# A change to a kernel

A Trainium2 kernel in Tile for eight cores. Each change is traced through the code before it is run; then its result is given, and at the end why.

## The inputs

From the reference program:

~~~python
D_MODEL = 1024
BATCH = 1
SEQ = 256
DEPTH = 2
N_MEM = 256
EPS = 1e-6
NEG = -1e30
NSA_HEAD_DIM = 64
NSA_HEADS = (D_MODEL // 2) // NSA_HEAD_DIM
NSA_KV_GROUPS = 2
NSA_Q_WIDTH = NSA_HEADS * NSA_HEAD_DIM
NSA_KV_WIDTH = NSA_KV_GROUPS * NSA_HEAD_DIM
L_CMP = 32
D_CMP = 16
CMP_HIDDEN = 2 * NSA_HEAD_DIM
L_SLC = 64
N_SLC_SEL = 16
WINDOW = 512
Q_BLOCK = 128
FORCE_BONUS = 1.0e3
SGU_WIDTH = D_MODEL // 4
SGU_GROUPS = 4
SGU_CHUNK = 128
POOL_WIDTH = D_MODEL // 4
POOL_WINDOWS = (2, 4, 8, 16)
N_BRANCH = 3
IN_SPLITS = (NSA_Q_WIDTH, 6 * NSA_KV_WIDTH, 3 * NSA_HEADS, 2 * SGU_WIDTH, POOL_WIDTH, N_BRANCH * D_MODEL)
IN_WIDTH = NSA_Q_WIDTH + 6 * NSA_KV_WIDTH + 3 * NSA_HEADS + 2 * SGU_WIDTH + POOL_WIDTH + N_BRANCH * D_MODEL
XA_HEADS = 4
XA_HEAD_DIM = 128
XA_WIDTH = XA_HEADS * XA_HEAD_DIM
PEER_HEADS = 8
PEER_KEYS = 128
PEER_EXPERTS = PEER_KEYS * PEER_KEYS
PEER_QDIM = 128
PEER_TOPK = 16
PEER_BLOCK = 128
kernel_name = "hybrid_nsa_sgu_pool_peer_block"
~~~

The reference program's inputs, by name, type and shape, before any split over the cores:

~~~text
x: bfloat16 [1, 256, 1024]
mem: bfloat16 [1, 256, 1024]
mix_norm: bfloat16 [2, 1024]
w_in: bfloat16 [2, 1024, 5144]
nsa_q_norm: bfloat16 [2, 64]
nsa_k_norm: bfloat16 [2, 3, 64]
cmp_pe: bfloat16 [2, 2, 32, 64]
cmp_w1: bfloat16 [2, 2, 32, 64, 128]
cmp_w2: bfloat16 [2, 2, 128, 64]
sgu_ln_g: bfloat16 [2, 256]
sgu_ln_b: bfloat16 [2, 256]
sgu_w: bfloat16 [2, 4, 128, 128]
sgu_b: bfloat16 [2, 4, 128]
pool_w: bfloat16 [2, 4, 64, 64]
pool_scale: bfloat16 [2, 256]
lift_a: bfloat16 [2, 512, 1024]
lift_b: bfloat16 [2, 256, 1024]
lift_c: bfloat16 [2, 256, 1024]
w_out: bfloat16 [2, 1024, 1024]
xa_norm: bfloat16 [2, 1024]
mem_norm: bfloat16 [2, 1024]
xa_wq: bfloat16 [2, 1024, 512]
xa_wk: bfloat16 [2, 1024, 512]
xa_wv: bfloat16 [2, 1024, 512]
xa_q_norm: bfloat16 [2, 128]
xa_k_norm: bfloat16 [2, 128]
xa_wo: bfloat16 [2, 512, 1024]
ffn_norm: bfloat16 [2, 1024]
peer_wq: bfloat16 [2, 1024, 1024]
peer_keys1: bfloat16 [2, 128, 64]
peer_keys2: bfloat16 [2, 128, 64]
peer_u: bfloat16 [2, 16384, 1024]
peer_v: bfloat16 [2, 16384, 1024]
~~~

## The kernel

This version passes the check below. Parts that the changes do not touch are left out, as marked.

~~~python
from concourse import bass, mybir
from concourse.kernels.custom_comms.mesh import (
    tile_mesh_allgather_device,
    tile_mesh_alltoall_device,
)
BF = mybir.dt.bfloat16
F16 = mybir.dt.float16
F32 = mybir.dt.float32
U32 = mybir.dt.uint32
A = mybir.ActivationFunctionType
O = mybir.AluOpType
AX = mybir.AxisListType.X
# ... lines 13 to 20 left out
def bc(ap, axis, n):
    ap = ap.unsqueeze(axis)
    shape = list(ap.shape)
    shape[axis] = n
    return ap.to_broadcast(shape)
def kernel(tc, ins, outs):
    nc = tc.nc
    V, S, P, T, Y = nc.vector, nc.scalar, nc.gpsimd, nc.tensor, nc.sync
    pids = {}
    def pid_of(eng):
        if id(eng) not in pids:
            pids[id(eng)] = eng.partition_id()
        return pids[id(eng)]
    with tc.sbuf_pool(name="const", bufs=1) as cp, tc.sbuf_pool(name="wts", bufs=1) as wp, \
            tc.sbuf_pool(name="act", bufs=1) as ap, tc.sbuf_pool(name="wk", bufs=2) as kp, \
            tc.psum_pool(name="ps", bufs=1) as pp:
        def ps(shape, dt=F32, tag="a", bufs=None):
            return pp.tile(shape, dt, name="ps_" + tag, tag=tag, bufs=bufs or {"a": 3, "tr": 2, "s": 3}[tag])
# ... lines 39 to 41 left out
        S.dma_start(out=xn[:, 1, :], in_=xsrc[:, 1, :])
        rowsm = cp.tile([16, 128], BF, name="rowsm")
        S.dma_start(out=rowsm[:], in_=ins["mix_norm"].rearrange("l (k p) -> (l k) p", p=128))
        S.preload_act_table_set(LNEXP)
        W = {}
        def load_win(l):
            big = wp.tile([128, 16384], BF, name="bigA", tag="A32")
            W["bigA"] = big
            w = big[:, 0:11808].rearrange("p (k c) -> p k c", k=8)
            src = ins["w_in"][l].rearrange("(k p) c -> p k c", p=128)
            def ld(eng, o, n, col):
                eng.dma_start(out=w[:, :, o:o + n], in_=src[:, :, bass.ds(col, n)])
# ... lines 54 to 72 stand in the diff
        def load_merge(l):
            w = W["in"]
            r = pid_of(Y)
            src = ins["w_in"][l].rearrange("(k p) c -> p k c", p=128)
            for n in range(3):
                Y.dma_start(out=w[:, :, 1092 + 128 * n:1220 + 128 * n], in_=src[:, :, bass.ds(r * 128 + (2072 + 1024 * n), 128)])
# ... lines 79 to 84 stand in the diff
        P.dma_start(out=rows[64:66, :], in_=ins["xa_q_norm"][:, :])
        P.dma_start(out=rows[66:68, :], in_=ins["xa_k_norm"][:, :])
        S.dma_start(out=rows[68:70, 0:64], in_=ins["nsa_q_norm"][:, :])
        S.dma_start(out=rows[68:70, 64:128], in_=ins["nsa_q_norm"][:, :])
        S.dma_start(out=rows[70:72, :], in_=ins["nsa_k_norm"][:, 1:3, :].rearrange("l a d -> l (a d)"))
        P.dma_start(out=rows[72:74, 0:64], in_=ins["nsa_k_norm"][:, 0, :])
        rq = pid_of(P)
        P.dma_start(out=rows[74:76, 64:128], in_=ins["pool_scale"][:, bass.ds((rq // 2) * 64, 64)])
        for l in range(2):
            for c in range(2):
# ... lines 95 to 105 stand in the diff
        V.memset(mneg[:], 0.0)
        P.affine_select(out=mneg[:], in_=mneg[:], pattern=[[-1, 128]], compare_op=O.is_ge, fill=NEG, base=0, channel_multiplier=1)
        cneg = cp.tile([128, 2, 15], BF, name="cneg")
        V.memset(cneg[:], 0.0)
        P.affine_select(out=cneg[:], in_=cneg[:], pattern=[[128, 2], [-16, 15]], compare_op=O.is_ge, fill=NEG, base=-31, channel_multiplier=1)
        cmask = cp.tile([128, 2, 15], F32, name="cmask")
        V.memset(cmask[:], 1.0)
        P.affine_select(out=cmask[:], in_=cmask[:], pattern=[[128, 2], [-16, 15]], compare_op=O.is_ge, fill=0.0, base=-31, channel_multiplier=1)
        ones = cp.tile([128, 128], F32, name="ones")
        V.memset(ones[:], 1.0)
        onesb = cp.tile([1, 64], BF, name="onesb")
        V.memset(onesb[:], 1.0)
        bones = cp.tile([128, 128], F32, name="bones")
# ... lines 119 to 136 left out
        V.tensor_reduce(out=mblk[:], in_=idf[:].rearrange("p (h t) -> p h t", h=4), axis=AX, op=O.add)
# ... lines 138 to 146 left out
        V.reciprocal(icnt[:], icnt[:])
        def rstd_from(out, in_, n):
            S.activation(out=out, in_=in_, func=A.Ln, bias=eps[0:out.shape[0], 0:1], scale=1.0 / n)
            S.activation(out=out, in_=out, func=A.Exp, scale=-0.5)
        H = ap.tile([128, 8, 2, 256], F16, name="H0", tag="H")
        s0 = wp.tile([128, 4096], F32, name="s0", tag="pq")
# ... lines 153 to 170 stand in the diff
        V.tensor_copy(colsm[:], pt[:])
        onesB = cp.tile([128, 128], BF, name="onesB")
# ... lines 173 to 193 stand in the diff
                              mybir.DependencyInfo(mybir.DependencyClass.NoSync, mybir.DependencyReason.DATA), reason="order")
        def split(hi, lo, src, tmp_src=None):
            V.tensor_copy(hi, src)
            if lo is not None:
                V.tensor_tensor(lo, src, hi, O.subtract)
        def gelu(out, src_ps, shape, tag):
            p, n = shape
            t = kp.tile([128, 320], F32, name="g_t", tag="g_t")[0:p, 0:n]
            S.activation(out=t, in_=src_ps, func=A.Square)
            V.scalar_tensor_tensor(t, t, 1.0 / C_GELU, src_ps, O.add, O.mult)
            V.tensor_scalar(t, t, -25.0 / C_GELU, None, O.max)
            S.activation(out=t, in_=t, func=A.Exp, scale=-S_GELU * C_GELU)
            S.activation(out=t, in_=t, func=A.Ln, bias=one1[0:p, 0:1])
            S.activation(out=t, in_=t, func=A.Exp, scale=-1.0)
            V.tensor_tensor(out, src_ps, t, O.mult)
        def norm_T(x, gain, hi, lo):
            d = F32 if lo is not None else BF
            sq = kp.tile([128, 8, 32], d, name="n_sq", tag="n_sq", bufs=1)
# ... lines 212 to 215 left out
            for k in range(8):
                T.matmul(p[:], lhsT=(ones if lo is not None else onesB)[:], rhs=sq[:, k, :], start=k == 0, stop=k == 7)
            r = kp.tile([128, 32], F32, name="n_r", tag="n_r")
            rstd_from(r[:], p[:], 1024)
            if lo is None:
                V.tensor_tensor(hi, xg[:], bc(r[:], 1, 8), O.mult)
# ... lines 222 to 234 stand in the diff
            for c in range(2):
                w1 = ins["cmp_w1"][l, c]
                for b in range(2):
                    Y.dma_start(out=cw[64 * b:64 * b + 64, c], in_=w1[16 * b:16 * b + 16].rearrange("a d e -> d a e"))
            W["cmp1"] = cw
            c2 = wp.tile([128, 2, 64], BF, name="cmp2", tag="cmp2")
            Y.dma_start(out=c2[:], in_=ins["cmp_w2"][l].rearrange("c e d -> e c d"))
            W["cmp2"] = c2
            sw = wp.tile([128, 128], BF, name="sguw", tag="sguw")
            Y.dma_start(out=sw[:], in_=ins["sgu_w"][l, bass.ds(r // 2, 1), :, :].rearrange("a t s -> (a t) s"))
            W["sguw"] = sw
            sb = wp.tile([1, 128], BF, name="sgub", tag="sgub")
# ... lines 247 to 260 left out
        def load_b(l):
            big = wp.tile([128, 16384], BF, name="bigB", tag="B32")
# ... lines 263 to 269 left out
        def load_c(l):
            t = wp.tile([128, 8, 1024], BF, name="pq", tag="pq")
            Y.dma_start(out=t[:], in_=ins["peer_wq"][l].rearrange("(k p) c -> p k c", p=128))
            W["pq"] = t
            kn = wp.tile([128, 128], BF, name="pkn", tag="pkn")
            Y.dma_start(out=kn[:, 0:64], in_=ins["peer_keys1"][l])
            Y.dma_start(out=kn[:, 64:128], in_=ins["peer_keys2"][l])
            W["pkn"] = kn
# ... lines 278 to 284 left out
        def mem_prep():
            mn = memT["mn"]
            S.activation(out=junk, in_=mn[:], func=A.Square, accum_out=st[:, 2:3])
            rstd_from(st[:, 3:4], st[:, 2:3], 1024)
            mh = s0[:, 3072:4096]
            V.tensor_scalar(mh, mn[:], st[:, 3:4], None, O.mult)
            m = ap.tile([128, 8, 128], F32, name="memT")
            for k in range(0, 8, 2):
                p = ps([128, 256], tag="tr")
                for j in range(2):
                    T.transpose(p[:, j * 128:j * 128 + 128], mh[:, (k + j) * 128:(k + j + 1) * 128], idf[:])
                V.tensor_copy(m[:, k:k + 2, :], p[:].rearrange("p (a b) -> p a b", a=2))
            memT["m"] = m
        def kv_load(l):
            r = pid_of(Y)
            wkv = ap.tile([128, 2, 8, 128], BF, name="wkv", tag="h4" if l else "x4")
            memT[l] = wkv
            for i, nm in enumerate(("xa_wk", "xa_wv")):
                Y.dma_start(out=wkv[:, i], in_=ins[nm][l].rearrange("(k p) c -> p k c", p=128)[:, :, bass.ds((r // 2) * 128, 128)])
        def kv_prep(l):
            np_ = 2 if l == 0 else 1
            DT = F32 if l == 0 else F16
            wkv = memT[l]
            m = memT["m"]
            mh = ap.tile([128, 8, 2, 128], F16, name="mhT", tag="PO")
            for k in range(8):
                V.tensor_scalar(mh[:, k, 0, :], m[:, k, :], col(G_MEM + 8 * l + k), None, O.mult)
                if np_ == 2:
                    V.scalar_tensor_tensor(mh[:, k, 1, :], m[:, k, :], col(G_MEM + 8 * l + k), mh[:, k, 0, :], O.mult, O.subtract)
            pk = ps([128, 128], tag="s")
            pv = ps([128, 128], tag="s")
            n = 8 * np_
            for i in range(n):
                k, j = divmod(i, np_)
                T.matmul(pk[:], lhsT=wkv[:, 0, k, :], rhs=mh[:, k, j, :], start=i == 0, stop=i == n - 1)
            for i in range(n):
                k, j = divmod(i, np_)
                T.matmul(pv[:], lhsT=mh[:, k, j, :], rhs=wkv[:, 1, k, :], start=i == 0, stop=i == n - 1)
            kv = ap.tile([128, 2, 128], DT, name="kvp", tag="kvp")
            V.tensor_copy(kv[:, 1, :], pv[:])
            sq = kp.tile([128, 128], F32, name="kv_sq", tag="kv_sq", bufs=1)
            S.activation(out=sq[:], in_=pk[:], func=A.Square)
            p2 = ps([128, 128], tag="s")
            T.matmul(p2[:], lhsT=ones[:], rhs=sq[:], start=True, stop=True)
            rs = kp.tile([128, 128], F32, name="kv_r", tag="kv_r", bufs=1)
            rstd_from(rs[:], p2[:], 128)
            V.scalar_tensor_tensor(kv[:, 0, :], pk[:], col(66 + l), rs[:], O.mult, O.mult)
            kvr = ap.tile([128, 8, 2, 128], DT, name="kvr", tag="kvr1" if l else "kvr")
            tile_mesh_allgather_device(tc, kvr[:].rearrange("p r a b -> p r (a b)"), kv[:].rearrange("p a b -> p (a b)"),
# ... lines 334 to 343 stand in the diff
                    p = ps([128, 8, 128], BF, tag="tr")
                    for k in range(8):
# ... lines 346 to 352 stand in the diff
            for a in range(0, 16, 4):
                Y.dma_start(out=vt[:, a:a + 4, :], in_=ins["peer_v"][l, a * 128:(a + 4) * 128, :].rearrange("(a p) d -> p a d", p=128))
            UT["vt"] = vt
        def layer(l, H, X, Hr=None):
            np_ = 2 if l == 0 else 1
            DT, ident, SQ, BON, ON = (F32, idf, F32, bones, ones) if l == 0 else (F16, idh, BF, bonesB, onesB)
            w = W["in"]
            rv = pid_of(V)
            def hmm(out, lhsT, hsrc=None):
                n = 8 * np_
                for i in range(n):
                    k, j = divmod(i, np_)
                    if hsrc is None:
                        rhs = H[:, k, j, :] if l == 0 else Hr[:, :, k, :]
                    else:
                        rhs = hsrc[:, k, j, :]
                    T.matmul(out, lhsT=lhsT(k), rhs=rhs, start=i == 0, stop=i == n - 1)
            def hmm_nat(out, hsrc, lo, hi, rhs):
                n = 8 * np_
                for i in range(n):
                    k, j = divmod(i, np_)
                    T.matmul(out, lhsT=hsrc[:, k, j, lo:hi], rhs=rhs(k), start=i == 0, stop=i == n - 1)
            def headnorm(pz, gain, name):
                sq = kp.tile([128, 256], SQ, name="h_sq", tag="h_sq", bufs=1)
                S.activation(out=sq[:], in_=pz[:], func=A.Square)
                p2 = ps([128, 256], tag="s")
                T.matmul(p2[:], lhsT=BON[:], rhs=sq[:], start=True, stop=True)
                r = kp.tile([128, 256], F32, name="h_r", tag="h_r", bufs=1)
                rstd_from(r[:], p2[:], 64)
# ... lines 382 to 399 stand in the diff
                for b in range(2):
                    sl = slice(64 * b, 64 * b + 64)
                    src = raw[sl, 16 * b:16 * b + 240].rearrange("p (n a) -> p a n", a=16)
# ... lines 403 to 499 stand in the diff
            gelu(vg[:], pv[:], (128, 320), "v")
            bs = kp.tile([128, 6], F32, name="bs", tag="bs")
            V.bn_stats(out=bs[:], in_=vg[:, 0:256])
# ... lines 503 to 505 left out
            rstd_from(rl[:], mv[:, 1:2], 1)
            vn = kp.tile([128, 64], F32, name="vn", tag="vn")
            V.tensor_scalar(vn[:], vg[:, 256:320], mv[:, 0:1], rl[:, 0:1], O.subtract, O.mult)
            V.tensor_tensor(vn[:], vn[:], W["sgugb"][:, 0, :], O.mult)
# ... lines 510 to 530 stand in the diff
            wsum = ap.tile([128, 5, 256], F32, name="wsum", tag="scr12")
            V.tensor_copy(wsum[hi, 4, :], pp_[hi, :])
            prev = wsum[:, 4, :]
# ... lines 534 to 540 left out
            ws_ = wsum[hi, bass.ds(rv // 2, 1), :].rearrange("p a b -> p (a b)")
            V.tensor_scalar(dsel[hi], ws_, iwin[hi, bass.ds(rv // 2, 1)], None, O.mult)
            V.tensor_tensor(dsel[hi, 0:16], wsum[hi, bass.ds(rv // 2, 1), 0:16].rearrange("p a b -> p (a b)"),
                            icnt[hi, bass.ds(rv // 2, 1), :].rearrange("p a b -> p (a b)"), O.mult)
# ... lines 545 to 571 stand in the diff
            pl = ps([128, 256], tag="a")
            for r in range(8):
                for j in range(np_):
                    T.matmul(pl[:], lhsT=la[0:64, r, :], rhs=OA[0:64, r, j, 0:256], start=r + j == 0, stop=r == 7 and j == np_ - 1)
            V.tensor_tensor(ms[:], pl[:], G3[:, 0, :], O.mult)
# ... lines 577 to 588 left out
            V.tensor_tensor(mt[:], pl[:], G3[:, 2, :], O.mult)
            V.tensor_tensor(ms[:], ms[:], mt[:], O.add)
            MP = ap.tile([128, 8, np_, 32], F16, name="MP", tag="MP")
            m3 = ms[:].rearrange("p (r t) -> p r t", r=8)
            split(MP[:, :, 0, :], MP[:, :, 1, :] if np_ == 2 else None, m3)
# ... lines 594 to 599 stand in the diff
                for dc in range(8):
                    for i in range(n):
                        k, j = divmod(i, np_)
                        T.matmul(po[:, dc, :], lhsT=wt[:, k, dc * 128:dc * 128 + 128], rhs=src(k, j), start=i == 0, stop=i == n - 1)
                V.tensor_tensor(X[:], X[:], po[:], O.add)
# ... lines 605 to 610 stand in the diff
                for i in range(n):
                    k, j = divmod(i, np_)
                    T.matmul(pq[:, h, :], lhsT=W["xq"][:, k, h * 128:h * 128 + 128], rhs=hx[:, j, k, :], start=i == 0, stop=i == n - 1)
            sq = kp.tile([128, 128], SQ, name="xq_sq", tag="kv_sq", bufs=1)
            S.activation(out=sq[:], in_=pq[:].rearrange("p a b -> p (a b)"), func=A.Square)
            p2 = ps([128, 128], tag="s")
            T.matmul(p2[:], lhsT=ON[:], rhs=sq[:], start=True, stop=True)
            rx = kp.tile([128, 128], F32, name="xq_r", tag="kv_r", bufs=1)
# ... lines 619 to 624 stand in the diff
                for m in range(2):
                    T.matmul(pS[32 * h:32 * h + 32, m * 128:m * 128 + 128], lhsT=xq[:, 32 * h:32 * h + 32], rhs=kvr[:, 2 * h + m, 0, :],
# ... lines 627 to 641 stand in the diff
                    T.matmul(po[:, h, :], lhsT=kvr[:, 2 * h + a, 1, :], rhs=xpt[:, a, h * 32:h * 32 + 32], start=a == 0, stop=a == 1)
# ... lines 643 to 655 stand in the diff
                for i in range(n):
                    k, j = divmod(i, np_)
                    T.matmul(pq[:, h, :], lhsT=W["pq"][:, k, h * 128:h * 128 + 128], rhs=hf[:, j, k, :], start=i == 0, stop=i == n - 1)
            q = kp.tile([128, 256], DT, name="rq", tag="rq", bufs=1)
            V.tensor_copy(q[:], pq[:].rearrange("p a b -> p (a b)"))
            pt = ps([128, 128], BF, tag="tr")
# ... lines 662 to 664 left out
            S12 = ap.tile([128, 2, 2, 128], F32, name="S12", tag="S12")
            for b in range(2):
                p_ = ps([128, 2, 128], tag="s")
                sl = slice(64 * b, 64 * b + 64)
# ... lines 669 to 671 left out
            V12 = kp.tile([128, 2, 2, 16], F32, name="V12", tag="V12")
            I12 = kp.tile([128, 2, 2, 16], U32, name="I12", tag="I12")
            def top16(vals, idxs, data, tmp):
                V.max(out=vals[:, 0:8], in_=data)
                V.max_index(out=idxs[:, 0:8], in_max=vals[:, 0:8], in_values=data)
                V.match_replace(out=tmp, in_to_replace=vals[:, 0:8], in_values=data, imm_value=-3e38)
                V.max(out=vals[:, 8:16], in_=tmp)
# ... lines 679 to 686 stand in the diff
            ci = kp.tile([128, 2, 16], U32, name="ci", tag="ci")
            for hh in range(2):
                cand = kp.tile([128, 16, 16], F32, name="cand", tag="cand", bufs=1)
                V.tensor_tensor(cand[:], bc(V12[:, hh, 0, :], 2, 16), bc(V12[:, hh, 1, :], 1, 16), O.add)
                tmp = kp.tile([128, 256], F32, name="tk2", tag="tk2", bufs=1)
                top16(cv[:, hh], ci[:, hh], cand[:].rearrange("p a b -> p (a b)"), tmp[:])
# ... lines 693 to 716 left out
            for hh in range(2):
                pr = ps([128, 3, 32], tag="s")
                sl = slice(64 * hh, 64 * hh + 64)
# ... lines 720 to 723 left out
            for t4 in range(0, 32, 4):
                pg = ps([128, 4, 128], tag="s")
# ... lines 726 to 735 left out
            ut, vt = UT["ut"], UT["vt"]
# ... lines 737 to 757 left out
            for dc in range(8):
                pv = ps([128, 256], tag="a")
# ... lines 760 to 771 left out
            V.tensor_tensor(X[:], X[:], pf[:].rearrange("p (k t) -> p k t", k=8), O.add)
        load_a(0)
        load_merge(0)
# ... lines 775 to 781 stand in the diff
        H1r = ap.tile([128, 8, 8, 32], F16, name="H1r", tag="PO")
        tile_mesh_allgather_device(tc, H1r[:].rearrange("p r k t -> p r (k t)"), hm[:].rearrange("p k t -> p (k t)"),
                                   "R p f -> S p R f", replica_groups=GROUPS)
        H1 = ap.tile([128, 8, 1, 256], F16, name="H1", tag="H")
# ... lines 786 to 797 left out
        big = wp.tile([128, 16384], BF, name="bigY", tag="A32")
# ... lines 799 to 801 left out
~~~

## The check

Each version is built for the chip and then run in the instruction-level simulator with its race detector on. The run must end, and the outputs must be finite and agree with the reference within bounds. A version can fail by a data race, a semaphore race, a deadlock, NaN or inf, wrong values, a read of memory that it has not written, or a refusal by the build. The simulator fills memory that was never written with NaN and refuses most reads of bytes that still belong to an earlier tile. Tile gives a tile its slot at its first write; tiles of one tag take their slots in the order in which the code first writes them, while other ready work may be reordered; a deadlock over slots is found when the kernel is built.

## Change 1, to the kernel above

~~~diff
--- before.py
+++ after.py
@@ -54,19 +54,19 @@
             r = pid_of(Y)
             g, q2 = r // 4, r // 2
             ld(Y, 0, 64, r * 64)
-            V.tensor_copy(w[:, :, 64:128], w[:, :, 0:64])
+            P.tensor_copy(w[:, :, 64:128], w[:, :, 0:64])
             ld(Y, 384, 64, g * 64 + (512 + 256))
             ld(Y, 448, 64, g * 64 + (512 + 512))
             ld(Y, 128, 64, g * 64 + 512)
-            V.tensor_copy(w[:, :, 192:256], w[:, :, 128:192])
+            P.tensor_copy(w[:, :, 192:256], w[:, :, 128:192])
             ld(Y, 256, 64, g * 64 + (512 + 128))
-            V.tensor_copy(w[:, :, 320:384], w[:, :, 256:320])
+            P.tensor_copy(w[:, :, 320:384], w[:, :, 256:320])
             ld(Y, 512, 64, g * 64 + (512 + 384))
             ld(Y, 576, 64, g * 64 + (512 + 640))
             ld(Y, 640, 3, r * 3 + 1280)
             ld(Y, 644, 256, 1304 + 256)
-            rv = pid_of(V)
-            V.tensor_copy(w[:, :, 900:964], w[:, :, bass.ds((rv // 2) * 64 + 644, 64)])
+            rp = pid_of(P)
+            P.tensor_copy(w[:, :, 900:964], w[:, :, bass.ds((rp // 2) * 64 + 644, 64)])
             ld(Y, 964, 64, q2 * 64 + 1304)
             ld(Y, 1028, 64, q2 * 64 + 1816)
             W["in"] = w
@@ -79,6 +79,11 @@
         load_win(0)
         rows = cp.tile([128, 128], BF, name="rows")
         rows2 = cp.tile([64, 128], BF, name="rows2")
+        idf = cp.tile([128, 128], F32, name="idf")
+        P.memset(idf[:], 1.0)
+        P.affine_select(out=idf[:], in_=idf[:], pattern=[[-1, 128]], compare_op=O.is_equal, fill=0.0, base=0, channel_multiplier=1)
+        idb = cp.tile([128, 128], BF, name="idb")
+        V.tensor_copy(idb[:], idf[:])
         V.memset(rows[:], 0.0)
         for i, nm in ((1, "xa_norm"), (2, "mem_norm"), (3, "ffn_norm")):
             P.dma_start(out=rows[16 * i:16 * i + 16, :], in_=ins[nm].rearrange("l (k p) -> (l k) p", p=128))
@@ -95,11 +100,6 @@
                 i = (l * 2 + c) * 16
                 P.dma_start(out=rows2[i:i + 16, :].rearrange("a (b d) -> a b d", b=2),
                             in_=ins["cmp_pe"][l, c].rearrange("(b a) d -> a b d", b=2))
-        idf = cp.tile([128, 128], F32, name="idf")
-        V.memset(idf[:], 1.0)
-        P.affine_select(out=idf[:], in_=idf[:], pattern=[[-1, 128]], compare_op=O.is_equal, fill=0.0, base=0, channel_multiplier=1)
-        idb = cp.tile([128, 128], BF, name="idb")
-        V.tensor_copy(idb[:], idf[:])
         idh = cp.tile([128, 128], F16, name="idh")
         V.tensor_copy(idh[:], idf[:])
         mneg = cp.tile([128, 128], BF, name="mneg")
@@ -153,18 +153,21 @@
         hn = s0[:, 0:2048].rearrange("p (a d) -> p a d", a=2)
         st = cp.tile([128, 4], F32, name="st")
         junk = s0[:, 2048:3072]
-        def x0_stage():
+        def x0_stage(after):
             for a in range(2):
                 S.activation(out=junk, in_=xn[:, a, :], func=A.Square, accum_out=st[:, a:a + 1])
             rstd_from(st[:, 0:2], st[:, 0:2], 1024)
             for a in range(2):
                 V.tensor_scalar(hn[:, a, :], xn[:, a, :], st[:, a:a + 1], None, O.mult)
-            for k in range(8):
-                p = ps([128, 256], tag="tr")
-                for a in range(2):
-                    T.transpose(p[:, a * 128:a * 128 + 128], hn[:, a, k * 128:k * 128 + 128], idf[:])
-                S.activation(out=H[:, k, 0, :], in_=p[:], func=A.Copy, scale=colsm[:, k:k + 1])
-                V.scalar_tensor_tensor(H[:, k, 1, :], p[:], colsm[:, k:k + 1], H[:, k, 0, :], O.mult, O.subtract)
+            for k in range(10):
+                if k < 8:
+                    p = ps([128, 256], tag="tr" if k % 2 else "s")
+                    for a in range(2):
+                        T.transpose(p[:, a * 128:a * 128 + 128], hn[:, a, k * 128:k * 128 + 128], idf[:])
+                    S.activation(out=H[:, k, 0, :], in_=p[:], func=A.Copy, scale=colsm[:, k:k + 1])
+                    V.scalar_tensor_tensor(H[:, k, 1, :], p[:], colsm[:, k:k + 1], H[:, k, 0, :], O.mult, O.subtract)
+                if k >= 2:
+                    after(k - 2)
         colsm = cp.tile([128, 16], F32, name="colsm")
         pt = ps([128, 16], BF, tag="tr")
         T.transpose(pt[:], rowsm[:], idb[0:16, 0:16])
@@ -173,21 +176,29 @@
         P.tensor_copy(onesB[:], ones[:])
         bonesB = cp.tile([128, 128], BF, name="bonesB")
         P.tensor_copy(bonesB[:], bones[:])
-        x0_stage()
         cols = cp.tile([128, 128], F32, name="cols")
         cols2 = cp.tile([128, 64], F32, name="cols2")
-        pt = ps([128, 128], BF, tag="tr")
-        T.transpose(pt[:], rows[:], idb[:])
-        V.tensor_copy(cols[:], pt[:])
-        pt = ps([128, 64], BF, tag="tr")
-        T.transpose(pt[:], rows2[:], idb[0:64, 0:64])
-        V.tensor_copy(cols2[:], pt[:])
+        qg = cp.tile([128, 4], F32, name="qg")
         G_MIX, G_XA, G_MEM, G_FFN = 0, 16, 32, 48
         def col(i):
             return cols[:, i:i + 1]
-        qg = cp.tile([128, 4], F32, name="qg")
-        V.tensor_scalar(qg[:, 0:2], cols[:, 68:70], 0.125, None, O.mult)
-        V.tensor_scalar(qg[:, 2:4], cols[:, 64:66], 128 ** -0.5, None, O.mult)
+        xo = ap.tile([32, 1024], BF, name="xo")
+        P.dma_start(out=xo[:], in_=ins["x"][0, bass.ds(rq * 32, 32), :])
+        X = ap.tile([128, 8, 32], F32, name="X")
+        def late_cols():
+            pt = ps([128, 128], BF, tag="tr")
+            T.transpose(pt[:], rows[:], idb[:])
+            V.tensor_copy(cols[:], pt[:])
+            pt = ps([128, 64], BF, tag="tr")
+            T.transpose(pt[:], rows2[:], idb[0:64, 0:64])
+            V.tensor_copy(cols2[:], pt[:])
+            V.tensor_scalar(qg[:, 0:2], cols[:, 68:70], 0.125, None, O.mult)
+            V.tensor_scalar(qg[:, 2:4], cols[:, 64:66], 128 ** -0.5, None, O.mult)
+        def x_own():
+            p = ps([128, 8, 32], BF, tag="tr")
+            for k in range(8):
+                T.transpose(p[:, k, :], xo[:, k * 128:k * 128 + 128], idb[0:32, 0:32])
+            V.tensor_copy(X[:], p[:])
         pre = {}
         def pin(ins_, after):
             tc.add_manual_dep(ins_.ins, after.ins.name,
@@ -222,13 +233,6 @@
             else:
                 V.tensor_tensor(xg[:], xg[:], bc(r[:], 1, 8), O.mult)
                 split(hi, lo, xg[:])
-        xo = ap.tile([32, 1024], BF, name="xo")
-        P.dma_start(out=xo[:], in_=ins["x"][0, bass.ds(rq * 32, 32), :])
-        X = ap.tile([128, 8, 32], F32, name="X")
-        p = ps([128, 8, 32], BF, tag="tr")
-        for k in range(8):
-            T.transpose(p[:, k, :], xo[:, k * 128:k * 128 + 128], idb[0:32, 0:32])
-        V.tensor_copy(X[:], p[:])
         def load_a(l):
             r = pid_of(Y)
             cw = W["bigA"][:, 12288:16384].rearrange("p (c a e) -> p c a e", c=2, a=16)
@@ -334,10 +338,12 @@
                                        "R p f -> S p R f", replica_groups=GROUPS)
             KVR[l] = kvr
         UT = {}
-        def load_u(l):
+        def u_alloc(l):
             big = wp.tile([128, 16384], BF, name="bigU", tag="A32")
-            ut = big[:].rearrange("p (a k e) -> p a k e", a=16, k=8)
-            for a in range(0, 16, 2):
+            UT["ut"] = big[:].rearrange("p (a k e) -> p a k e", a=16, k=8)
+        def u_block(l, b):
+            ut = UT["ut"]
+            for a in range(2 * b, 2 * b + 2, 2):
                 un = kp.tile([128, 2, 1024], BF, name="un", tag="un", bufs=2)
                 Y.dma_start(out=un[:], in_=ins["peer_u"][l, a * 128:(a + 2) * 128, :].rearrange("(a p) d -> p a d", p=128))
                 for j in range(2):
@@ -346,7 +352,6 @@
                         T.transpose(p[:, k, :], un[:, j, k * 128:(k + 1) * 128], idb[:])
                     V.tensor_copy(ut[:, a + j, 0:4], p[:, 0:4])
                     S.activation(out=ut[:, a + j, 4:8], in_=p[:, 4:8], func=A.Copy)
-            UT["ut"] = ut
         def load_v(l):
             big = wp.tile([128, 16384], BF, name="bigV", tag="B32")
             vt = big[:].rearrange("p (a d) -> p a d", a=16)
@@ -382,18 +387,40 @@
                 o = ap.tile([128, 256], DT, name=name, tag=name)
                 V.scalar_tensor_tensor(o[:], pz[:], gain, r[:], O.mult, O.mult)
                 return o
+            ms_ = tc.manual_schedule(engines={mybir.EngineType.PE})
+            ms_.__enter__()
             pq = ps([128, 256], tag="a")
-            hmm(pq[:], lambda k: w[:, k, 0:128])
+            pk = ps([128, 256], tag="a")
+            prs = [ps([128, 256], tag="a"), ps([128, 256], tag="s")]
+            def first(k):
+                for t, o in ((pq, 0), (pk, 384), (prs[0], 128), (prs[1], 256)):
+                    for j in range(np_):
+                        T.matmul(t[:], lhsT=w[:, k, o:o + 128], rhs=H[:, k, j, :] if l == 0 else Hr[:, :, k, :],
+                                 start=k + j == 0, stop=k == 7 and j == np_ - 1)
+            if l == 0:
+                x0_stage(first)
+                late_cols()
+            else:
+                for k in range(8):
+                    first(k)
+            OP = ap.tile([128, np_, 384], F16, name="OP", tag="OP")
+            P.memset(OP[64:128, :, 256:384], 0.0)
+            Hc = ap.tile([128, 8, np_, 128], F16, name="Hc", tag="h4")
+            V.tensor_copy(Hc[:], H[:, :, 0:np_, bass.ds((rv % 2) * 128, 128)])
+            vsw = ap.tile([128, 2, 2, 64], DT, name="vsw", tag="vsw")
+            gat = ap.tile([128, 2, 3], F32, name="gat", tag="gat")
+            def nat_v(a):
+                pv = ps([128, 131], tag="a")
+                hmm_nat(pv[:], H, a * 128, a * 128 + 128, lambda k: w[:, k, 512:643])
+                V.tensor_copy(vsw[:, a], pv[:, 0:128].rearrange("p (a b) -> p a b", a=2))
+                V.tensor_scalar(gat[:, a, :], pv[:, 128:131], -80.0, None, O.max)
+            nat_v(0)
             qn = headnorm(pq, qg[:, l:l + 1], "qn")
-            pk = ps([128, 256], tag="a")
-            hmm(pk[:], lambda k: w[:, k, 384:512])
             kn = headnorm(pk, col(70 + l), "kn")
             Xc = []
             for c in range(2):
-                pr = ps([128, 256], tag="a")
-                hmm(pr[:], lambda k: w[:, k, 128 + 128 * c:256 + 128 * c])
                 raw = kp.tile([128, 256], F32, name="raw", tag="raw", bufs=1)
-                S.activation(out=raw[:], in_=pr[:], func=A.Copy)
+                S.activation(out=raw[:], in_=prs[c][:], func=A.Copy)
                 xc = ap.tile([128, np_, 16, 15], F16, name=f"xc{c}", tag=f"xc{c}")
                 xf = kp.tile([128, 16, 15], F32, name="xf", tag="xf", bufs=1)
                 pe = cols2[:, (l * 2 + c) * 16:(l * 2 + c) * 16 + 16]
@@ -403,97 +430,10 @@
                     V.tensor_tensor(xf[sl], src, bc(pe[sl], 2, 15), O.add)
                 split(xc[:, 0], xc[:, 1] if np_ == 2 else None, xf[:])
                 Xc.append(xc)
-            vsw = ap.tile([128, 2, 2, 64], DT, name="vsw", tag="vsw")
-            gat = ap.tile([128, 2, 3], F32, name="gat", tag="gat")
-            for a in range(2):
-                pv = ps([128, 131], tag="a")
-                hmm_nat(pv[:], H, a * 128, a * 128 + 128, lambda k: w[:, k, 512:643])
-                V.tensor_copy(vsw[:, a], pv[:, 0:128].rearrange("p (a b) -> p a b", a=2))
-                V.tensor_scalar(gat[:, a, :], pv[:, 128:131], -80.0, None, O.max)
+            nat_v(1)
             S.activation(out=gat[:], in_=gat[:], func=A.Exp, scale=-1.0)
             V.tensor_scalar(gat[:], gat[:], 1.0, None, O.add)
             V.reciprocal(gat[:], gat[:])
-            Hc = ap.tile([128, 8, np_, 128], F16, name="Hc", tag="h4")
-            V.tensor_copy(Hc[:], H[:, :, 0:np_, bass.ds((rv % 2) * 128, 128)])
-            hid = []
-            for c in range(2):
-                ph = ps([128, 15], tag="s")
-                n = 16 * np_
-                for i in range(n):
-                    a, j = divmod(i, np_)
-                    T.matmul(ph[:], lhsT=W["cmp1"][:, c, a, :], rhs=Xc[c][:, j, a, :], start=i == 0, stop=i == n - 1)
-                hg = kp.tile([128, 15], F32, name="hg", tag="hg")
-                gelu(hg[:], ph[:], (128, 15), "c")
-                hd = kp.tile([128, 2, 15], F16, name="hd", tag=f"hd{c}")
-                split(hd[:, 0], hd[:, 1] if np_ == 2 else None, hg[:])
-                hid.append(hd)
-            pc = ps([64, 15], tag="s")
-            for j in range(np_):
-                T.matmul(pc[:], lhsT=W["cmp2"][:, 0, :], rhs=hid[0][:, j, :], start=j == 0, stop=j == np_ - 1)
-            pvc = ps([15, 64], tag="s")
-            for j in range(np_):
-                T.matmul(pvc[:], lhsT=hid[1][:, j, :], rhs=W["cmp2"][:, 1, :], start=j == 0, stop=j == np_ - 1)
-            vc = kp.tile([15, 64], DT, name="vc", tag="vc", bufs=1)
-            V.tensor_copy(vc[:], pvc[:])
-            sq = kp.tile([64, 15], F32, name="c_sq", tag="c_sq")
-            S.activation(out=sq[:], in_=pc[:], func=A.Square)
-            p2 = ps([64, 15], tag="s")
-            T.matmul(p2[:], lhsT=bones[0:64, 0:64], rhs=sq[:], start=True, stop=True)
-            rc = kp.tile([64, 15], F32, name="c_r", tag="c_r")
-            rstd_from(rc[:], p2[:], 64)
-            kc = kp.tile([64, 15], DT, name="kc", tag="kc")
-            V.scalar_tensor_tensor(kc[:], pc[:], cols[0:64, 72 + l:73 + l], rc[:], O.mult, O.mult)
-            PT = [ap.tile([128, 384], DT, name=f"pt{b}", tag=f"pt{b}") for b in range(2)]
-            for b in range(2):
-                sl = slice(64 * b, 64 * b + 64)
-                pt = ps([128, 384], DT, tag="tr")
-                for a in range(2):
-                    nk = 128 * (a + 1)
-                    pS = ps([128, 256], tag="s")
-                    T.matmul(pS[:, 0:nk], lhsT=qn[sl, a * 128:a * 128 + 128], rhs=kn[sl, 0:nk], start=True, stop=False)
-                    T.matmul(pS[:, a * 128:nk], lhsT=idb[:], rhs=mneg[:], start=False, stop=True)
-                    m = kp.tile([128, 3], F32, name="sm", tag="sm", bufs=4)
-                    V.tensor_reduce(out=m[:, 0:1], in_=pS[:, 0:nk], axis=AX, op=O.max, negate=True)
-                    pe_ = kp.tile([128, 256], DT, name="pe_", tag="pe_", bufs=2)
-                    S.activation(out=pe_[:, 0:nk], in_=pS[:, 0:nk], func=A.Exp, bias=m[:, 0:1], accum_out=m[:, 1:2])
-                    V.reciprocal(m[:, 2:3], m[:, 1:2])
-                    V.tensor_scalar(pe_[:, 0:nk], pe_[:, 0:nk], m[:, 2:3], gat[:, a, 1 + b:2 + b], O.mult, O.mult)
-                    for k in range(a + 1):
-                        o = (k * 256 + a * 128) if k == 0 else 256
-                        T.transpose(pt[:, o:o + 128], pe_[:, k * 128:k * 128 + 128], ident[:])
-                if b == 0:
-                    S.activation(out=PT[b][:], in_=pt[:], func=A.Copy)
-                else:
-                    V.tensor_copy(PT[b][:], pt[:])
-            pcs = ps([128, 2, 15], tag="s")
-            for a in range(2):
-                T.matmul(pcs[:, a, :], lhsT=qn[0:64, a * 128:a * 128 + 128], rhs=kc[:], start=True, stop=False)
-                T.matmul(pcs[:, a, :], lhsT=idb[:], rhs=cneg[:, a, :], start=False, stop=True)
-            mc = kp.tile([128, 2], F32, name="mc", tag="mc")
-            V.tensor_reduce(out=mc[:], in_=pcs[:], axis=AX, op=O.max)
-            ce = kp.tile([128, 2, 15], F32, name="ce", tag="ce")
-            V.tensor_tensor(ce[:], pcs[:], bc(mc[:], 2, 15), O.subtract)
-            S.activation(out=ce[:], in_=ce[:], func=A.Exp)
-            V.tensor_tensor(ce[:], ce[:], cmask[:], O.mult)
-            V.tensor_reduce(out=mc[:], in_=ce[:], axis=AX, op=O.add)
-            V.tensor_scalar(mc[:], mc[:], 1e-30, None, O.max)
-            V.reciprocal(mc[:], mc[:])
-            V.tensor_tensor(mc[:], mc[:], gat[:, :, 0], O.mult)
-            cw_ = kp.tile([128, 2, 15], DT, name="cw_", tag="cw_")
-            V.tensor_tensor(cw_[:], ce[:], bc(mc[:], 2, 15), O.mult)
-            ptc = ps([15, 256], DT, tag="tr")
-            for a in range(2):
-                T.transpose(ptc[:, a * 128:a * 128 + 128], cw_[:, a, :], ident[:])
-            PTc = kp.tile([15, 256], DT, name="PTc", tag="PTc", bufs=1)
-            V.tensor_copy(PTc[:], ptc[:])
-            po = ps([64, 256], tag="a")
-            T.matmul(po[:], lhsT=vc[:], rhs=PTc[:], start=True, stop=False)
-            for b in range(2):
-                T.matmul(po[:], lhsT=vsw[:, 0, b, :], rhs=PT[b][:, 0:256], start=False, stop=False)
-                T.matmul(po[:, 128:256], lhsT=vsw[:, 1, b, :], rhs=PT[b][:, 256:384], start=False, stop=b == 1)
-            OP = ap.tile([128, np_, 384], F16, name="OP", tag="OP")
-            P.memset(OP[64:128, :, 256:384], 0.0)
-            split(OP[0:64, 0, 0:256], OP[0:64, 1, 0:256] if np_ == 2 else None, po[:])
             pv = ps([128, 320], tag="a")
             hmm_nat(pv[:], Hc, 0, 128, lambda k: w[:, k, 644:964])
             vg = ap.tile([128, 320], F32, name="vg", tag="vg")
@@ -510,21 +450,59 @@
             V.tensor_tensor(vn[:], vn[:], W["sgugb"][:, 1, :], O.add)
             vh = kp.tile([128, 2, 64], F16, name="vh", tag="vh")
             split(vh[:, 0], vh[:, 1] if np_ == 2 else None, vn[:])
-            pt = ps([128, 128], BF, tag="tr")
-            T.transpose(pt[:], W["sguw"][:], idb[:])
-            swT = kp.tile([128, 128], BF, name="swT", tag="swT", bufs=1)
-            V.tensor_copy(swT[:], pt[:])
-            P.affine_select(out=swT[:], in_=swT[:], pattern=[[1, 128]], compare_op=O.is_ge, fill=0.0, base=0, channel_multiplier=-1)
-            pm = ps([64, 128], tag="s")
-            T.matmul(pm[:], lhsT=onesb[:], rhs=W["sgub"][:], start=True, stop=False)
-            for j in range(np_):
-                T.matmul(pm[:], lhsT=vh[:, j, :], rhs=swT[:], start=False, stop=j == np_ - 1)
+            hid = []
+            for c in range(2):
+                ph = ps([128, 15], tag="s")
+                n = 16 * np_
+                for i in range(n):
+                    a, j = divmod(i, np_)
+                    T.matmul(ph[:], lhsT=W["cmp1"][:, c, a, :], rhs=Xc[c][:, j, a, :], start=i == 0, stop=i == n - 1)
+                hg = kp.tile([128, 15], F32, name="hg", tag="hg")
+                gelu(hg[:], ph[:], (128, 15), "c")
+                hd = kp.tile([128, 2, 15], F16, name="hd", tag=f"hd{c}")
+                split(hd[:, 0], hd[:, 1] if np_ == 2 else None, hg[:])
+                hid.append(hd)
+            PT = [ap.tile([128, 384], DT, name=f"pt{b}", tag=f"pt{b}") for b in range(2)]
+            PE_ = {}
+            def score(b, a):
+                sl = slice(64 * b, 64 * b + 64)
+                nk = 128 * (a + 1)
+                pS = ps([128, 256], tag="s")
+                T.matmul(pS[:, 0:nk], lhsT=qn[sl, a * 128:a * 128 + 128], rhs=kn[sl, 0:nk], start=True, stop=False)
+                T.matmul(pS[:, a * 128:nk], lhsT=idb[:], rhs=mneg[:], start=False, stop=True)
+                m = kp.tile([128, 3], F32, name="sm", tag="sm", bufs=4)
+                V.tensor_reduce(out=m[:, 0:1], in_=pS[:, 0:nk], axis=AX, op=O.max, negate=True)
+                pe_ = kp.tile([128, 256], DT, name="pe_", tag="pe_", bufs=3)
+                S.activation(out=pe_[:, 0:nk], in_=pS[:, 0:nk], func=A.Exp, bias=m[:, 0:1], accum_out=m[:, 1:2])
+                V.reciprocal(m[:, 2:3], m[:, 1:2])
+                V.tensor_scalar(pe_[:, 0:nk], pe_[:, 0:nk], m[:, 2:3], gat[:, a, 1 + b:2 + b], O.mult, O.mult)
+                PE_[b, a] = pe_
+            def trans(b):
+                pt = ps([128, 384], DT, tag="tr")
+                for a in range(2):
+                    for k in range(a + 1):
+                        o = a * 128 if k == 0 else 256
+                        T.transpose(pt[:, o:o + 128], PE_[b, a][:, k * 128:k * 128 + 128], ident[:])
+                if b == 0:
+                    S.activation(out=PT[b][:], in_=pt[:], func=A.Copy)
+                else:
+                    V.tensor_copy(PT[b][:], pt[:])
+            score(0, 0)
+            score(0, 1)
+            score(1, 0)
+            score(1, 1)
             pu = ps([64, 128], tag="a")
             hmm(pu[:], lambda k: w[:, k, 964:1028], Hc)
             ug = kp.tile([64, 128], F32, name="ug", tag="ug", bufs=1)
             gelu(ug[:], pu[:], (64, 128), "u")
-            V.tensor_tensor(ug[:], ug[:], pm[:], O.mult)
-            split(OP[0:64, 0, 256:384], OP[0:64, 1, 256:384] if np_ == 2 else None, ug[:])
+            pc = ps([64, 15], tag="s")
+            for j in range(np_):
+                T.matmul(pc[:], lhsT=W["cmp2"][:, 0, :], rhs=hid[0][:, j, :], start=j == 0, stop=j == np_ - 1)
+            pvc = ps([15, 64], tag="s")
+            for j in range(np_):
+                T.matmul(pvc[:], lhsT=hid[1][:, j, :], rhs=W["cmp2"][:, 1, :], start=j == 0, stop=j == np_ - 1)
+            vc = kp.tile([15, 64], DT, name="vc", tag="vc", bufs=1)
+            V.tensor_copy(vc[:], pvc[:])
             pp_ = ps([128, 256], tag="a")
             hmm(pp_[64:128, :], lambda k: w[:, k, 1028:1092])
             hi = slice(64, 128)
@@ -545,27 +523,83 @@
             V.tensor_tensor(dsel[hi], dsel[hi], wsum[hi, 4, :], O.subtract)
             dh = kp.tile([128, 2, 256], F16, name="dh", tag="dh", bufs=1)
             split(dh[hi, 0], dh[hi, 1] if np_ == 2 else None, dsel[hi])
+            sq = kp.tile([64, 15], F32, name="c_sq", tag="c_sq")
+            S.activation(out=sq[:], in_=pc[:], func=A.Square)
+            p2 = ps([64, 15], tag="s")
+            T.matmul(p2[:], lhsT=bones[0:64, 0:64], rhs=sq[:], start=True, stop=True)
+            rc = kp.tile([64, 15], F32, name="c_r", tag="c_r")
+            rstd_from(rc[:], p2[:], 64)
+            kc = kp.tile([64, 15], DT, name="kc", tag="kc")
+            V.scalar_tensor_tensor(kc[:], pc[:], cols[0:64, 72 + l:73 + l], rc[:], O.mult, O.mult)
+            trans(0)
+            pt = ps([128, 128], BF, tag="tr")
+            T.transpose(pt[:], W["sguw"][:], idb[:])
+            swT = kp.tile([128, 128], BF, name="swT", tag="swT", bufs=1)
+            V.tensor_copy(swT[:], pt[:])
+            P.affine_select(out=swT[:], in_=swT[:], pattern=[[1, 128]], compare_op=O.is_ge, fill=0.0, base=0, channel_multiplier=-1)
+            pcs = ps([128, 2, 15], tag="s")
+            for a in range(2):
+                T.matmul(pcs[:, a, :], lhsT=qn[0:64, a * 128:a * 128 + 128], rhs=kc[:], start=True, stop=False)
+                T.matmul(pcs[:, a, :], lhsT=idb[:], rhs=cneg[:, a, :], start=False, stop=True)
+            mc = kp.tile([128, 2], F32, name="mc", tag="mc")
+            V.tensor_reduce(out=mc[:], in_=pcs[:], axis=AX, op=O.max)
+            ce = kp.tile([128, 2, 15], F32, name="ce", tag="ce")
+            V.tensor_tensor(ce[:], pcs[:], bc(mc[:], 2, 15), O.subtract)
+            S.activation(out=ce[:], in_=ce[:], func=A.Exp)
+            V.tensor_tensor(ce[:], ce[:], cmask[:], O.mult)
+            V.tensor_reduce(out=mc[:], in_=ce[:], axis=AX, op=O.add)
+            V.tensor_scalar(mc[:], mc[:], 1e-30, None, O.max)
+            V.reciprocal(mc[:], mc[:])
+            V.tensor_tensor(mc[:], mc[:], gat[:, :, 0], O.mult)
+            cw_ = kp.tile([128, 2, 15], DT, name="cw_", tag="cw_")
+            V.tensor_tensor(cw_[:], ce[:], bc(mc[:], 2, 15), O.mult)
+            G3 = ap.tile([128, 3, 256], F32, name="G3", tag="G3")
+            def gate(n):
+                pg = ps([128, 256], tag="a")
+                hmm(pg[:], lambda k: w[:, k, 1092 + 128 * n:1220 + 128 * n])
+                V.tensor_scalar(G3[:, n, :], pg[:], -40.0, None, O.max)
+            gate(0)
+            trans(1)
+            pm = ps([64, 128], tag="s")
+            T.matmul(pm[:], lhsT=onesb[:], rhs=W["sgub"][:], start=True, stop=False)
+            for j in range(np_):
+                T.matmul(pm[:], lhsT=vh[:, j, :], rhs=swT[:], start=False, stop=j == np_ - 1)
+            V.tensor_tensor(ug[:], ug[:], pm[:], O.mult)
+            split(OP[0:64, 0, 256:384], OP[0:64, 1, 256:384] if np_ == 2 else None, ug[:])
+            ptc = ps([15, 256], DT, tag="tr")
+            for a in range(2):
+                T.transpose(ptc[:, a * 128:a * 128 + 128], cw_[:, a, :], ident[:])
+            PTc = kp.tile([15, 256], DT, name="PTc", tag="PTc", bufs=1)
+            V.tensor_copy(PTc[:], ptc[:])
+            if l == 0:
+                x_own()
+                mem_prep()
+                load_c(0)
+            gate(1)
             py = ps([128, 256], tag="s")
             for j in range(np_):
                 T.matmul(py[hi], lhsT=W["poolw"][hi, :], rhs=dh[hi, j, :], start=j == 0, stop=j == np_ - 1)
             V.tensor_scalar(dsel[hi], py[hi], cols[hi, 74 + l:75 + l], None, O.mult)
             split(OP[hi, 0, 0:256], OP[hi, 1, 0:256] if np_ == 2 else None, dsel[hi])
+            po = ps([64, 256], tag="a")
+            T.matmul(po[:], lhsT=vc[:], rhs=PTc[:], start=True, stop=False)
+            for b in range(2):
+                T.matmul(po[:], lhsT=vsw[:, 0, b, :], rhs=PT[b][:, 0:256], start=False, stop=False)
+                T.matmul(po[:, 128:256], lhsT=vsw[:, 1, b, :], rhs=PT[b][:, 256:384], start=False, stop=b == 1)
+            split(OP[0:64, 0, 0:256], OP[0:64, 1, 0:256] if np_ == 2 else None, po[:])
             OA = ap.tile([128, 8, np_, 384], F16, name="OA", tag="scr12")
             tile_mesh_allgather_device(tc, OA[:].rearrange("p r j f -> p r (j f)"), OP[:].rearrange("p j f -> p (j f)"),
                                        "R p f -> S p R f", replica_groups=GROUPS)
-            if l == 0:
-                kv_load(1)
-                mem_prep()
-                kv_prep(0)
-                kv_prep(1)
-            G3 = ap.tile([128, 3, 256], F32, name="G3", tag="G3")
-            for n in range(3):
-                pg = ps([128, 256], tag="a")
-                hmm(pg[:], lambda k: w[:, k, 1092 + 128 * n:1220 + 128 * n])
-                V.tensor_scalar(G3[:, n, :], pg[:], -40.0, None, O.max)
+            gate(2)
             S.activation(out=G3[:], in_=G3[:], func=A.Exp, scale=-1.0)
             S.activation(out=G3[:], in_=G3[:], func=A.Ln, bias=one1[:, 0:1])
             S.activation(out=G3[:], in_=G3[:], func=A.Exp, scale=-1.0)
+            if l == 0:
+                kv_prep(0)
+                kv_load(1)
+            u_alloc(l)
+            u_block(l, 0)
+            u_block(l, 1)
             la = W["lift"]
             ms = kp.tile([128, 256], F32, name="ms", tag="ms", bufs=1)
             mt = kp.tile([128, 256], F32, name="mt", tag="mt", bufs=1)
@@ -594,6 +628,9 @@
             MR = ap.tile([128, 8, np_, 32], F16, name="MR", tag="MR")
             tile_mesh_alltoall_device(tc, MR[:].rearrange("p r j t -> p r (j t)"), MP[:].rearrange("p r j t -> p r (j t)"),
                                       replica_groups=GROUPS)
+            u_block(l, 2)
+            if l == 0:
+                kv_prep(1)
             def proj(wt, nk, src):
                 po = ps([128, 8, 32], tag="s")
                 n = nk * np_
@@ -605,6 +642,7 @@
             proj(W["wo"], 8, lambda k, j: MR[:, k, j, :])
             hx = kp.tile([128, 2, 8, 32], F16, name="hx", tag="hx", bufs=1)
             norm_T(X[:], cols[:, G_XA + 8 * l:G_XA + 8 * l + 8], hx[:, 0], hx[:, 1] if np_ == 2 else None)
+            u_block(l, 3)
             pq = ps([128, 4, 32], tag="s")
             n = 8 * np_
             for h in range(4):
@@ -619,6 +657,7 @@
             rstd_from(rx[:], p2[:], 128)
             xq = kp.tile([128, 128], DT, name="xqn", tag="xqn", bufs=1)
             V.scalar_tensor_tensor(xq[:], pq[:].rearrange("p a b -> p (a b)"), qg[:, 2 + l:3 + l], rx[:], O.mult, O.mult)
+            u_block(l, 4)
             kvr = KVR[l]
             pS = ps([128, 256], tag="s")
             for h in range(4):
@@ -627,15 +666,17 @@
                              start=True, stop=True)
             m = kp.tile([128, 3], F32, name="xm", tag="sm", bufs=4)
             V.tensor_reduce(out=m[:, 0:1], in_=pS[:], axis=AX, op=O.max, negate=True)
-            pe_ = kp.tile([128, 256], DT, name="xpe", tag="pe_", bufs=2)
+            pe_ = kp.tile([128, 256], DT, name="xpe", tag="pe_", bufs=3)
             S.activation(out=pe_[:], in_=pS[:], func=A.Exp, bias=m[:, 0:1], accum_out=m[:, 1:2])
             V.reciprocal(m[:, 2:3], m[:, 1:2])
             V.tensor_scalar(pe_[:], pe_[:], m[:, 2:3], None, O.mult)
+            u_block(l, 5)
             pt = ps([128, 2, 128], DT, tag="tr")
             for a in range(2):
                 T.transpose(pt[:, a, :], pe_[:, a * 128:a * 128 + 128], ident[:])
             xpt = kp.tile([128, 2, 128], DT, name="xpt", tag="xpt", bufs=1)
             V.tensor_copy(xpt[:], pt[:])
+            u_block(l, 6)
             po = ps([128, 4, 32], tag="s")
             for h in range(4):
                 for a in range(2):
@@ -643,13 +684,14 @@
             xoh = kp.tile([128, 2, 4, 32], F16, name="xoh", tag="xoh", bufs=1)
             split(xoh[:, 0], xoh[:, 1] if np_ == 2 else None, po[:])
             proj(W["xo"], 4, lambda k, j: xoh[:, j, k, :])
-            load_u(l)
             load_v(l)
             hf = kp.tile([128, 2, 8, 32], F16, name="hf", tag="hf", bufs=1)
             norm_T(X[:], cols[:, G_FFN + 8 * l:G_FFN + 8 * l + 8], hf[:, 0], hf[:, 1] if np_ == 2 else None)
             HF = ap.tile([128, 8, 8, 32], F16, name="HF", tag="h4")
             tile_mesh_allgather_device(tc, HF[:].rearrange("p r k t -> p r (k t)"), hf[:, 0].rearrange("p k t -> p (k t)"),
                                        "R p f -> S p R f", replica_groups=GROUPS)
+            u_block(l, 7)
+            ms_.__exit__(None, None, None)
             pq = ps([128, 8, 32], tag="s")
             n = 8 * np_
             for h in range(8):
@@ -679,8 +721,8 @@
                 V.max_index(out=idxs[:, 8:16], in_max=vals[:, 8:16], in_values=tmp)
             for hh in range(2):
                 for b in range(2):
-                    tmp = kp.tile([128, 128], F32, name="tk", tag="tk", bufs=1)
-                    top16(V12[:, hh, b], I12[:, hh, b], S12[:, hh, b, :], tmp[:])
+                    tmp = kp.tile([128, 256], F32, name="tk", tag="tk2", bufs=1)[:, 0:128]
+                    top16(V12[:, hh, b], I12[:, hh, b], S12[:, hh, b, :], tmp)
             I12f = kp.tile([128, 2, 2, 16], F32, name="I12f", tag="I12f")
             V.tensor_copy(I12f[:], I12[:])
             cv = kp.tile([128, 2, 16], F32, name="cv", tag="cv")
@@ -775,7 +817,6 @@
         mem_load()
         kv_load(0)
         load_b(0)
-        load_c(0)
         layer(0, H, X)
         hm = kp.tile([128, 8, 32], F16, name="hm", tag="hm", bufs=1)
         norm_T(X[:], colsm[:, 8:16], hm[:], None, )
~~~

### Trace

1. The diff, hunk by hunk.
- `load_win`: four `V.tensor_copy` on `w` become `P.tensor_copy`; `rv` becomes `rp = pid_of(P)`.
- `idf`, `idb` are built earlier; the memset moves to P.
- `x0_stage(after)`: ten trips, PSUM tags `s` and `tr` alternate, callback two trips behind.
- `late_cols`, `x_own`: transposes of `rows`, `rows2`, `xo` become functions; `cols`, `cols2`, `qg`, `X` are allocated early.
- `load_u` splits into `u_alloc` and `u_block(l, b)`, tags `A32`, `un`, `tr`.
- `layer`: a PE manual schedule; reordered NSA, SGU, pool and gates; tags `a` (3), `s` (3), `tr` (2); `pe_` goes from 2 to 3 buffers.
- `kv_prep(1)` follows the all-to-all; `kv_load(1)` follows `kv_prep(0)`; `load_c(0)` follows `mem_prep`.
- Scratch `tk` becomes a slice of `tk2`.

2. Pool copies. `P.tensor_copy(w[:, :, 64:128], w[:, :, 0:64])` is SBUF to SBUF in BF, and each Q7 core serves its own 16 partitions on both sides. The source columns are written by `ld(Y, 0, 64, ...)`, an ordinary tracked dependence. The dynamic copy reads 644 + (rp//2)*64: for rp=0, 644:708; for rp=7, 836:900, inside the loaded 644:900. Its register belongs to P, the engine using it. `rv = pid_of(V)` still precedes the uses in `layer`. Legal, closed.

3. Moved names. `P.memset(idf[:], 1.0)` and `affine_select` precede the `idb` copy, and `idb` precedes the `rowsm` transpose. `late_cols()` runs in layer 0 before `headnorm(pq, qg[:, l:l + 1], ...)`, before `pe = cols2[...]` and before every `col(...)` of `kv_prep`. `x_own()` writes `X` before the first `proj`. `rq` exists when the `xo` DMA is written. Every first read has its writer.

4. `x0_stage(first)`. Trip 0 puts p0 in `s`, trip 1 p1 in `tr`, trip 2 p2 in `s` and then calls `first(0)`, which first writes pq, pk, prs[0] (all three `a` slots) and prs[1] (third `s` slot). Trip 4 needs an `s` slot: p0 is freed by the ScalarE copy and VectorE subtract, neither of which needs later PE work. Trips 8 and 9 only call `first(6)` and `first(7)`. The callback covers 0..7; start is at k+j=0, stop at k=7, j=np_-1. Do the four interleaved groups clear each other's bits? The Trainium skill's PSUM page says a first matmul clears its whole 2 KiB bank over the written quadrants; the four groups sit in four separate tiles, each padded to a bank, so no.

5. `nat_v(0)` needs an `a` slot while pq, pk, prs[0] hold all three, and PE order is now fixed. pq is released only after `headnorm`, whose `T.matmul(p2[:], lhsT=BON[:], ...)` stands behind `nat_v(0)`. Is that a cycle? prs[0] is read only by `S.activation(out=raw[:], in_=prs[c][:], func=A.Copy)` with c=0. That needs no later PE instruction, and `raw` has a free slot. ScalarE is not in `engines={mybir.EngineType.PE}`, so the copy may go ahead of the waiting headnorm work. Slots come from a free pool, so prs[0]'s slot serves pv. Then p2 for q takes one of the two `s` slots besides prs[1]. `nat_v(1)` follows both headnorms. No cycle; this is a narrow point.

6. prs[1] waits for the second `raw` (bufs=1), released by the c=0 VectorE additions, which need `cols2`. Those precede in dependence and need no later PE instruction. The two `ph` tiles then find `s` slots; their gelu chains contain no PE work.

7. Scores: four `pe_` tiles on three slots. Scores (0,0), (0,1), (1,0) fill them. pS(1,1) is written by PE, but its Exp cannot write a fourth `pe_` until `trans(0)` reads the first two. Can PE reach `trans(0)`? In between, `s` needs pc, pvc and p2: pS(1,1) holds one slot, pc the second (until `kc`, which needs p2), pvc the third. `V.tensor_copy(vc[:], pvc[:])` frees the third and p2 takes it. Three slots suffice exactly. pu and pp_ use `a`, freed by gelu and by `wsum`. `trans(0)` then runs, pe_(0,0) and pe_(0,1) are released, the fourth Exp runs, and `trans(1)` comes later. Closed by the vc copy.

8. Content of `trans`: a=0,k=0 goes to 0; a=1,k=0 to 128; a=1,k=1 to 256, equal to the old expression. At F32 the tile is 384*4=1536 bytes, one bank. `tr` then carries the SGU transpose, `trans(1)`, ptc, `x_own` and `mem_prep`; each evacuation needs no later PE instruction.

9. Remaining attention and pool. pcs comes after kc; pm reads vh and swT, already written in the code. `po` comes after PTc, vc and both PT. All regions of OP are written before the allgather: 0:64 by po and ug, 64:128 cols 0:256 by dsel, 64:128 cols 256:384 by the early `P.memset`. `wsum` precedes OA in `scr12`, and its readers do not need OA.

10. `A32`: bigU takes bigA's slot. The last printed `w` read is `gate(2)`, the last `cmp1` read is in `ph`; both precede `u_block(l, 0)` in PE order. The two first transposes may occupy `tr` while the evacuation waits for the release, which needs nothing behind them. Could `lift`, read later, live in bigA? Its load is left out; `la[0:64, r, :]` spans 8*128=1024 columns, and 11808..12288 leaves 480 between w and cw. So it does not fit. The blocks b=0..7 cover a=0..15; the last precedes the use of `ut`.

11. `h4`: Hc (last read pu), wkv for l=1, then HF. `kv_prep(1)` reads wkv before HF is gathered. `PO`: the mh tiles of `kv_prep(0)` and `kv_prep(1)`, and later H1r. `pq` in wp: s0 is last used in `mem_prep`, and `load_c(0)` is written after it. In `kv_prep`, pk, pv, p2 need three `s` slots, all free after py; pv also frees by a copy. In `kv_prep(1)` that copy needs `kvp`, freed by the first allgather, whose inputs are earlier on PE.

12. Collectives become OA, kvr, MR, kvr1, HF, the same order of writing on all cores, with separate destination tiles. kvr1 is read only in layer 1. No new wait depends on a later collective.

13. Tail. In cross attention pq and p2 share `s` with free slots, and the interleaved `u_block` uses only `tr`. `tmp = kp.tile(...)[:, 0:128]` has top16's old width; `tk2` is reused serially on VectorE. Space: `pe_` adds 256*4=1024 bytes, `tk` gives back 512; growth is 512 bytes and the total cannot be formed from printed lines.

14. Weighing. No unwritten read, no changed arithmetic and no untracked access was found. The riskiest new access is the first write of pv in `nat_v(0)` under fixed PE order; it closes by `S.activation(out=raw[:], in_=prs[c][:], func=A.Copy)`, which frees prs[0] with no later matmul. The pe_ wait closes by the vc copy. The leftover risk is a slot deadlock at build or the 512 bytes. The forecast is a pass.

Verdict before the run: it passes the check (chance of passing: 77 in 100).

### Result

The version passed the check.

## Why change 1 passed

A near version deadlocked:

~~~text
concourse.bass_interp.DeadlockException: Deadlock detected!
Tile OP_2443 (needed by I-2444, InstMemset from kernel.py::407) is waiting for a slot of tag 'OP' (without tag= or offset=, a tile's tag is its name) of pool 'act' (bufs=1); all of that tag's slots are held by OP_391.
Tile wkv_253 (needed by I-254, InstDMACopy from kernel.py::307) is waiting for a slot of tag 'x4' of pool 'act' (bufs=1); all of that tag's slots are held by xn_109.
Tile s0_213 (needed by I-273, InstActivation from kernel.py::158) is waiting for a slot of tag 'pq' of pool 'wts' (bufs=1); all of that tag's slots are held by pq_260.
[cut]
~~~

From that version to this one:

~~~diff
--- before.py
+++ after.py
@@ -575,4 +575,5 @@
                 x_own()
                 mem_prep()
+                load_c(0)
             gate(1)
             py = ps([128, 256], tag="s")
@@ -817,5 +818,4 @@
         kv_load(0)
         load_b(0)
-        load_c(0)
         layer(0, H, X)
         hm = kp.tile([128, 8, 32], F16, name="hm", tag="hm", bufs=1)
~~~

The fragile place is tag `pq` of pool `wts`. `s0 = wp.tile([128, 4096], F32, name="s0", tag="pq")` shares its slot with the `peer_wq` tile of `load_c`, and the near version's message shows that slot held by `pq_260` while `s0_213` waits. Tiles of one tag get their slot in the order of first writes.

The change moves the first writes of `s0` (`junk`, `hn`) from the top-level `x0_stage()` call into `layer`, through `x0_stage(first)`. The near version still called `load_c(0)` before `layer(0, H, X)`, so the weight DMA was written first and took the slot. The first Square into `junk` then waited for it. The readers of the `pq` weights lie far behind the norm of x, so they could not run. The message's other lines fit: `xn_109` keeps `x4` because that Square reads `xn`, so `wkv_253` waits; the layer 1 `OP_2443` waits for `OP_391`.

This version places `load_c(0)` directly after `mem_prep()`, whose `mh = s0[:, 3072:4096]` and its transposes are the last printed uses of `s0`. The weights now follow `s0` in the slot and still come before their query matmuls. The rule, slots in written order, comes from the stated check; the pair comes from the message.

On a chip. No chip run of this version is shown, and a pass in the simulator leaves that open.

The trace in hindsight. The forecast was right. Step 11 decided it: "s0 is last used in `mem_prep`, and `load_c(0)` is written after it". It did not draw out that the old call position would have deadlocked, and step 14 named `nat_v(0)` as the riskiest place instead. One step overstates: step 7 makes the fourth `pe_` wait until `trans(0)` has read the first two, but it needs one slot, which the first transpose of `trans(0)`, the last read of `pe_` (0,0), frees; its conclusion stands. Recounted: 4096 F32 and 8 × 1024 BF are each 16384 bytes per partition, so one slot fits both; `pe_` grows by at most 1024 bytes and the dropped `tk` returns 512. Step 10's placement of `lift` rests on a left-out load, and step 13's space total was not formed. The pass settles the slot-cycle and space doubts for the build.

To carry over. When a change moves a tile's first write into a later call, list every tile of the same tag and check that any whose first write must come second is still first written after the moved tile's first write. The last use is not the limit: the kernel before the change wrote `load_c(0)` ahead of `mem_prep()` and passed.
